# Transformer block with pooling, latent attention, memory attention and mixture of experts

A Trainium2 kernel in Tile, and a series of changes to it. Each change is traced through the code, then its result is given.

The trunk normalises 512 tokens, projects them into a pooling branch, a causal latent-attention branch with rotary keys and a memory-attention branch, gates and merges the three, and routes each token to two of 32 experts. Most trunk matmuls split both operands into a float32r high part and a low remainder and accumulate three products in PSUM. `Stream` brings trunk weights in by DMA to three `r` slots, splits them into three `wh` and `wl` slots with ScalarE plus the vector engine or GpSimd, and loads three chunks beyond those already split. Every SBUF or PSUM buffer is a tile with a tag and a fixed number of slots; generated semaphore waits order tracked reads and writes between engines, and a slot passes on after its tile's last access. The trunk is issued under `tc.manual_schedule()`; the experts follow in pairs, with an overflow loop guarded by `flag`.

## The inputs

The reference program's inputs, by name, type and shape:

~~~text
x: float32 [1, 512, 1024]
mem: float32 [1, 256, 1024]
positions: int32 [1, 512]
mix_norm_g: float32 [1, 1024]
w_in: float32 [1, 1024, 4800]
gate_b: float32 [1, 3, 1024]
q_norm_g: float32 [1, 384]
w_uq: float32 [1, 384, 1536]
kv_norm_g: float32 [1, 256]
w_uk: float32 [1, 256, 1024]
w_uv: float32 [1, 256, 1024]
pool_w: float32 [1, 4, 128, 128]
pool_scale: float32 [1, 512]
mem_norm_g: float32 [1, 1024]
w_mem_kv: float32 [1, 1024, 1024]
w_br_pool: float32 [1, 512, 1024]
w_br_mla: float32 [1, 1024, 1024]
w_br_mem: float32 [1, 512, 1024]
w_out: float32 [1, 1024, 1024]
ffn_norm_g: float32 [1, 1024]
w_router_group: float32 [1, 1024, 4]
b_router_group: float32 [1, 4]
w_router_expert: float32 [1, 1024, 32]
b_router_expert: float32 [1, 32]
w_gate_e: float32 [1, 32, 1024, 256]
w_up_e: float32 [1, 32, 1024, 256]
w_down_e: float32 [1, 32, 256, 1024]
final_norm_g: float32 [1024]
~~~

## The kernel

This version passes the check below.

~~~python
from contextlib import ExitStack
import numpy as np
import concourse.bass as bass
import concourse.tile as tile
from concourse import mybir
from concourse._compat import with_exitstack
F32 = mybir.dt.float32
F32R = mybir.dt.float32r
BF16 = mybir.dt.bfloat16
I32 = mybir.dt.int32
AF = mybir.ActivationFunctionType
OP = mybir.AluOpType
AX = mybir.AxisListType.X
PSUM = bass.MemoryType.PSUM
DRAM = bass.MemoryType.DRAM
T = 512
D = 1024
MEM = 256
KD = 8
HEADS = 8
XHEADS = 4
WINDOWS = (2, 4, 8, 16)
NG = 4
EPG = 8
NE = 32
DE = 256
CAP = 64
EPS = 1e-6
BIG = 1024.0
NEG = -1e30
PE_PAIRS = 4
C_IDENT, C_ONES, C_IOTA1, C_TOKS, C_IO4, C_IO32 = 0, 128, 256, 384, 512, 516
C_TOKID, C_TILE, C_INVF, C_SGN, C_CNT, C_END = 548, 552, 556, 557, 558, 622
B_IDENT, B_ONES, B_MASK, B_TRI = 0, 128, 256, 384
P_MIX, P_MEM, P_Q, P_KV, P_PS, P_GB, P_FFN, P_END = 0, 8, 16, 19, 21, 25, 49, 57
@with_exitstack
def trunk_and_moe(ctx, tc, a, out):
    nc = tc.nc
    v, s, g, pe = nc.vector, nc.scalar, nc.gpsimd, nc.tensor
    def pool(name, **kw):
        return tc.tile_pool(name=name, bufs=1, reuse_waits="tile", **kw)
    opened = []
    class Scope:
        def __init__(self, name, **kw):
            self.cm = pool(name, **kw)
            self.p = self.cm.__enter__()
            opened.append(self)
        def close(self):
            self.cm.__exit__(None, None, None)
            opened.remove(self)
    cst = Scope("cst").p
    U = Scope("u").p
    G2s = Scope("g2")
    G2 = G2s.p
    G1s = Scope("g1", side="right")
    G1 = G1s.p
    dram = Scope("dram", space=DRAM).p
    PAs = Scope("pa", space=PSUM)
    PA = PAs.p
    n = [0]
    def nm(b):
        n[0] += 1
        return f"{b}{n[0]}"
    def ut(dt=F32, shape=(128, 512)):
        return U.tile(list(shape), dt, tag="u", name=nm("u"), bufs=25)
    def gt(dt=F32, shape=(128, 512)):
        return G1.tile(list(shape), dt, tag="g", name=nm("g"), bufs=36)
    def mt(dt=F32, shape=(128, 512)):
        return G2.tile(list(shape), dt, tag="m", name=nm("m"), bufs=6)
    def rt(dt=F32, shape=(128, 1024)):
        return U.tile(list(shape), dt, tag="r", name=nm("r"), bufs=3)
    def bank(p, tag, bufs, shape=(128, 512)):
        return p.tile(list(shape), F32, tag=tag, name=nm(tag), bufs=bufs)
    def mmb():
        return bank(PA, "mm", 4)
    K = cst.tile([128, C_END], F32, name="K")
    PR = cst.tile([128, P_END], F32, name="PR")
    KB = cst.tile([128, 512], BF16, name="KB")
    ident = K[:, C_IDENT:C_IDENT + 128]
    ones = K[:, C_ONES:C_ONES + 128]
    eps = cst.tile([128, 1], F32, name="eps")
    wr = cst.tile([128, KD, 36], F32, name="wr")
    brb = cst.tile([128, 36], F32, name="brb")
    sync = nc.sync
    def sub_lo(lo, x, hi, eng):
        eng.tensor_tensor(lo, x, hi.bitcast(F32), op=OP.subtract)
    def split(hi, lo, x, eng=None, scale=None):
        if scale is None:
            s.copy(hi, x)
            sub_lo(lo, x, hi, eng or v)
        else:
            s.activation(hi, x, AF.Copy, scale=scale)
            v.scalar_tensor_tensor(lo, x, scale, hi.bitcast(F32), op0=OP.mult, op1=OP.subtract)
    def rsqrt(dst, ms, inv):
        s.activation(dst, ms, AF.Sqrt, bias=eps[:, 0:1], scale=inv)
        v.reciprocal(dst, dst)
    chunks = [("w_in", c, 1024) for c in range(6)]
    chunks += [("pool_w", None, 512)] + [("w_in", c, 1024) for c in range(6, 10)]
    chunks += [("w_mk", c, 1024) for c in range(4)] + [("w_mv", c, 1024) for c in range(4)]
    chunks += [("w_in", c, 1024) for c in range(10, 14)]
    chunks += [("w_in", 14 + b * 8 + d, 1024) for b in (1, 0, 2) for d in range(KD)]
    chunks += [("w_bpm", d, 1024) for d in range(KD)]
    chunks += [("w_r_", 0, 384), ("w_v", 0, 512), ("w_qk", 0, 640)]
    for h in range(HEADS):
        if h + 1 < HEADS:
            chunks.append(("w_qk", h + 1, 640))
        if h < 6:
            chunks.append(("w_v", (h + 1) // 2, 512) if h % 2 else ("w_r_", h // 2 + 1, 384))
    chunks += [("w_bl", d, 1024) for d in range(KD)] + [("w_o", d, 1024) for d in range(KD)]
    LD = 3
    class Stream:
        raw, done, at = {}, {}, 0
        nload = nsplit = 0
        def load(self, upto):
            while self.nload < min(upto, len(chunks)):
                name, i, cols = chunks[self.nload]
                r = rt()
                sync.dma_start(r[:, :cols], a[name] if i is None else a[name][i])
                self.raw[self.nload] = r
                self.nload += 1
        def split(self, upto):
            while self.nsplit < min(upto, len(chunks)):
                c = self.nsplit
                cols = chunks[c][2]
                r = self.raw.pop(c)
                hi = G2.tile([128, 1024], F32R, tag="wh", name=nm("wh"), bufs=3)
                lo = G2.tile([128, 1024], F32R, tag="wl", name=nm("wl"), bufs=3)
                s.copy(hi[:, :cols], r[:, :cols])
                sub_lo(lo[:, :cols], r[:, :cols], hi[:, :cols], v if c % 3 == 0 else g)
                self.done[c] = (hi, lo)
                self.nsplit += 1
        def use(self, name, i, ahead=1):
            c = self.at
            assert chunks[c][:2] == (name, i), (chunks[c], name, i)
            self.at += 1
            self.split(c + 1 + ahead)
            self.load(self.nsplit + LD)
            return self.done.pop(c)
    WS = Stream()
    def mm3(ps, terms, start=True, stop=True):
        m = len(terms)
        for i, (lh, ll, rh, rl) in enumerate(terms):
            pe.matmul(ps, lhsT=lh, rhs=rh, start=start and i == 0, stop=False)
            pe.matmul(ps, lhsT=lh, rhs=rl, start=False, stop=False)
        for i, (lh, ll, rh, rl) in enumerate(terms):
            pe.matmul(ps, lhsT=ll, rhs=rh, start=False, stop=stop and i == m - 1)
    def kterms(w, rhs, n=KD, base=0):
        return [(w[0][:, (base + k) * 128:(base + k + 1) * 128], w[1][:, (base + k) * 128:(base + k + 1) * 128], rhs[k][0], rhs[k][1])
                for k in range(n)]
    late = []
    def defer(n, f):
        late.append([n, f])
    def tick():
        for e in late:
            e[0] -= 1
        for e in [e for e in late if e[0] <= 0]:
            late.remove(e)
            e[1]()
    order = tc.manual_schedule()
    order.__enter__()
    sync.dma_start(PR, a["params"])
    g.memset(eps, EPS)
    xs, acc, acc2 = [], None, None
    sqs = []
    for k in range(KD):
        xr = mt()
        sync.dma_start(xr, a["xT"][:, k])
        if k == 0:
            WS.load(1)
        if k == 4:
            WS.load(2)
        h, l = ut(F32R), ut(F32R)
        gk = PR[:, P_MIX + k:P_MIX + k + 1]
        split(h, l, xr, scale=gk)
        if k == 0:
            WS.split(1)
        xs.append((h, l))
        sq = gt()
        if k % 2:
            s.activation(sq, xr, AF.Square)
            if acc is None:
                acc = sq
            else:
                v.tensor_tensor(acc, acc, sq, op=OP.add)
        else:
            g.tensor_tensor(sq, xr, xr, op=OP.mult)
            if acc2 is None:
                acc2 = sq
            else:
                sqs.append(sq)
    sync.dma_start(K, a["consts"])
    for sq in sqs:
        v.tensor_tensor(acc2, acc2, sq, op=OP.add)
    v.tensor_tensor(acc, acc, acc2, op=OP.add)
    rx = gt()
    def unit(name, i, rhs):
        w = WS.use(name, i)
        ps = mmb()
        mm3(ps, kterms(w, rhs))
        tick()
        return ps
    def inproj(c):
        return unit("w_in", c, xs)
    def scaled(ps, alloc, eng=None):
        z = alloc()
        v.tensor_tensor(z, ps, rx, op=OP.mult)
        return z
    def latent_start(pss):
        zs = [scaled(ps, gt) for ps in pss]
        sq = []
        for z in zs:
            q = mt()
            s.activation(q, z, AF.Square)
            sq.append(q)
        return zs, sq
    def latent_end(st, gcol, res):
        zs, sq = st
        ps = mmb()
        for i, q in enumerate(sq):
            pe.matmul(ps, lhsT=ones, rhs=q, start=i == 0, stop=i == len(sq) - 1)
        r = mt()
        rsqrt(r, ps, 1.0 / (128 * len(zs)))
        for i, z in enumerate(zs):
            v.scalar_tensor_tensor(z, z, PR[:, gcol + i:gcol + i + 1], r, op0=OP.mult, op1=OP.mult)
            h, l = gt(F32R), gt(F32R)
            split(h, l, z, g)
            res.append((h, l))
    p0 = inproj(0)
    p1 = inproj(1)
    ps = mmb()
    pe.matmul(ps, lhsT=ones, rhs=acc, start=True, stop=True)
    rsqrt(rx, ps, 1.0 / D)
    kb = mt()
    sync.dma_start(kb, a["consts_b"])
    s.copy(KB, kb)
    sync.dma_start(wr, a["w_r"])
    sync.dma_start(brb, a["b_r"].broadcast_to([128, 36]))
    ckv, cq = [], []
    p2 = inproj(2)
    lkv = latent_start((p0, p1))
    p3 = inproj(3)
    p4 = inproj(4)
    latent_end(lkv, P_KV, ckv)
    lq = latent_start((p2, p3, p4))
    pos = mt(I32)
    sync.dma_start(pos, a["positions"].broadcast_to([128, T]))
    ang = gt()
    v.tensor_copy(ang, pos)
    v.tensor_scalar(ang, ang, K[:, C_INVF:C_INVF + 1], None, op0=OP.mult)
    TWO_PI = 2.0 * np.pi
    c1 = 6.28125
    c2 = 2029.0 / 2 ** 20
    c3 = float(TWO_PI - c1 - c2)
    MAGIC = 12582912.0
    PI_LO = 3.1415925
    sgn = K[:, C_SGN:C_SGN + 1]
    tabs = []
    def table(quarter):
        t, m = gt(), mt()
        v.tensor_scalar(m, ang, 1.0 / TWO_PI, 0.25 * quarter, op0=OP.mult, op1=OP.add)
        v.tensor_scalar(m, m, MAGIC, -MAGIC, op0=OP.add, op1=OP.add)
        v.scalar_tensor_tensor(t, m, -c1, ang, op0=OP.mult, op1=OP.add)
        v.scalar_tensor_tensor(t, m, -c2, t, op0=OP.mult, op1=OP.add)
        v.scalar_tensor_tensor(t, m, -c3, t, op0=OP.mult, op1=OP.add)
        v.tensor_scalar(t, t, float(np.pi / 2) * quarter, PI_LO, op0=OP.add, op1=OP.min)
        v.tensor_scalar(t, t, -PI_LO, None, op0=OP.max)
        s.activation(t, t, AF.Sin)
        tabs.append(t)
    table(1)
    table(0)
    cos, sin = tabs
    v.tensor_scalar(sin, sin, sgn, None, op0=OP.mult)
    def rope_a(src):
        x, b = mt(), mt()
        for q in range(4):
            o = (q ^ 1) * 32
            s.copy(b[q * 32:(q + 1) * 32], src[o:o + 32])
        v.tensor_tensor(x, src, cos, op=OP.mult)
        g.tensor_tensor(b, b, sin, op=OP.mult)
        g.tensor_tensor(x, x, b, op=OP.add)
        return x
    p5 = inproj(5)
    latent_end(lq, P_Q, cq)
    kr = scaled(p5, mt)
    K2, kl = gt(F32R), gt(F32R)
    split(K2, kl, rope_a(kr))
    ms = []
    macc = [None]
    def mem_prep(k2):
        mr = mt(F32, (128, 2, MEM))
        sync.dma_start(mr, a["memT"][:, 2 * k2:2 * k2 + 2])
        h, l = ut(F32R, (128, 2, MEM)), ut(F32R, (128, 2, MEM))
        for j in range(2):
            split(h[:, j], l[:, j], mr[:, j], scale=PR[:, P_MEM + 2 * k2 + j:P_MEM + 2 * k2 + j + 1])
            ms.append((h[:, j], l[:, j]))
        sq = mt()
        s.activation(sq, mr.rearrange("p a b -> p (a b)"), AF.Square)
        if macc[0] is None:
            macc[0] = sq
        else:
            g.tensor_tensor(macc[0], macc[0], sq, op=OP.add)
    yp = [None] * 4
    pw = WS.use("pool_w", None)
    for gi, w in enumerate(WINDOWS):
        u = scaled(inproj(6 + gi), mt)
        cur = u
        d = 1
        while d < w:
            nx = mt()
            v.tensor_tensor(nx[:, d:], cur[:, d:], cur[:, :T - d], op=OP.add)
            g.tensor_copy(nx[:, :d], cur[:, :d])
            cur = nx
            d *= 2
        e = w - 1
        v.tensor_tensor(cur[:, :e], cur[:, :e], K[:, C_CNT + 16 * gi:C_CNT + 16 * gi + e], op=OP.mult)
        v.scalar_tensor_tensor(cur, cur, 1.0 / w, u, op0=OP.mult, op1=OP.subtract)
        h, l = mt(F32R), mt(F32R)
        split(h, l, cur, g)
        def mix(gi=gi, h=h, l=l):
            ps = mmb()
            sl = slice(gi * 128, (gi + 1) * 128)
            mm3(ps, [(pw[0][:, sl], pw[1][:, sl], h, l)])
            yh, yl = gt(F32R), gt(F32R)
            split(yh, yl, ps, scale=PR[:, P_PS + gi:P_PS + gi + 1])
            yp[gi] = (yh, yl)
        defer(1, mix)
        mem_prep(gi)
    g.tensor_tensor(macc[0][:, :MEM], macc[0][:, :MEM], macc[0][:, MEM:], op=OP.add)
    rm = gt()
    rmp = cst.tile([128, 2], F32, name="rmp")
    def mem_norm():
        st = mmb()
        pe.matmul(st[:, :MEM], lhsT=ones, rhs=macc[0][:, :MEM], start=True, stop=True)
        rsqrt(rm[:, :MEM], st[:, :MEM], 1.0 / D)
        st = mmb()
        for j in range(2):
            pe.matmul(st[:, j:j + 1], lhsT=macc[0][:, j * 128:(j + 1) * 128], rhs=ones[:, 0:1], start=True, stop=True)
        rsqrt(rmp, st[:, 0:2], 1.0 / D)
    km = []
    for h_ in range(XHEADS):
        w = WS.use("w_mk", h_)
        ps = mmb()
        mm3(ps[:, :MEM], kterms(w, ms))
        if h_ == 0:
            tick()
            mem_norm()
        t = mt()
        v.tensor_tensor(t[:, :MEM], ps[:, :MEM], rm[:, :MEM], op=OP.mult)
        kk = gt(F32R)
        split(kk[:, :MEM], kk[:, MEM:], t[:, :MEM])
        km.append(kk)
    vps = [mmb(), mmb()]
    for c in range(4):
        w = WS.use("w_mv", c)
        for j in range(2):
            js = slice(j * 128, (j + 1) * 128)
            mm3(vps[j], [(ms[2 * c + i][0][:, js], ms[2 * c + i][1][:, js], w[0][:, i * 512:(i + 1) * 512], w[1][:, i * 512:(i + 1) * 512])
                         for i in range(2)], start=c == 0, stop=c == 3)
    vm = []
    for j in range(2):
        h, l = gt(F32R), gt(F32R)
        split(h, l, vps[j], scale=rmp[:, j:j + 1])
        vm.append((h, l))
    xq = []
    for h_ in range(XHEADS):
        z = scaled(inproj(10 + h_), mt)
        h, l = ut(F32R), ut(F32R)
        split(h, l, z, scale=128.0 ** -0.5)
        xq.append((h, l))
    def softmax(S, w):
        st4 = cst.tile([128, 4], F32, tag="st4", name=nm("st4"), bufs=6)
        v.reduce_max(st4[:, 0:1], S[:, :w], axis=AX, negate=True)
        P = mt()
        s.activation(P[:, :w], S[:, :w], AF.Exp, bias=st4[:, 0:1], accum_out=st4[:, 1:2])
        def finish():
            v.reciprocal(st4[:, 2:3], st4[:, 1:2])
            g.tensor_scalar(P[:, :w], P[:, :w], st4[:, 2:3], 1.0, op0=OP.mult, op1=OP.mult)
        return P, finish
    def ptile():
        return G2.tile([128, 1664], F32R, tag="pt", name=nm("pt"), bufs=2)
    G1big = cst.tile([128, KD, T], F32, tag="acc", name="g1big", bufs=1)
    gates = [[None] * KD for _ in range(3)]
    gext = []
    def gate_alloc(b, d):
        if b == 1:
            return G1big[:, d]
        if b == 0 or d == 0:
            return ut()
        if d <= 5:
            return gt()
        if not gext:
            gext.append(ptile())
        return gext[0][:, (d - 6) * 512:(d - 5) * 512].bitcast(F32)
    sig = []
    def gate_units():
        for b in (1, 0, 2):
            for d in range(KD):
                w = WS.use("w_in", 14 + b * 8 + d)
                ps = mmb()
                tm = kterms(w, xs)
                for k, (lh, ll, rh, rl) in enumerate(tm):
                    pe.matmul(ps, lhsT=lh, rhs=rh, start=k == 0, stop=False)
                    pe.matmul(ps, lhsT=lh, rhs=rl, start=False, stop=False)
                    if k == 5:
                        yield
                for k, (lh, ll, rh, rl) in enumerate(tm):
                    pe.matmul(ps, lhsT=ll, rhs=rh, start=False, stop=k == KD - 1)
                t = gate_alloc(b, d)
                v.tensor_tensor(t, ps, rx, op=OP.mult)
                gates[b][d] = t
                c = P_GB + b * 8 + d
                f = (lambda t=t, c=c: s.activation(t, t, AF.Sigmoid, bias=PR[:, c:c + 1]))
                if sig is not None and mem_busy[0]:
                    sig.append(f)
                else:
                    f()
                yield
    mem_busy = [True]
    GU = gate_units()
    def fill():
        next(GU, None)
        tick()
    zero = rt()
    g.memset(zero, 0.0)
    Y = dram.tile([2 * T, D], F32, name="Y")
    for i in range(8):
        sync.dma_start(Y[i * 128:(i + 1) * 128], zero)
    ym = []
    for h_ in range(XHEADS):
        qh, ql = xq[h_]
        ph, pl = ptile(), ptile()
        Ps = []
        for i in range(4):
            S = bank(PA, "s", 2)
            qs = slice(i * 128, (i + 1) * 128)
            mm3(S[:, :MEM], [(qh[:, qs], ql[:, qs], km[h_][:, :MEM], km[h_][:, MEM:])])
            P, fin = softmax(S, MEM)
            Ps.append(P)
            defer(1, fin)
            if i % 2:
                fill()
        for i in range(4):
            qs = slice(i * 128, (i + 1) * 128)
            tp = bank(PA, "tp", 2, (128, 4, 128))
            for j in range(2):
                pe.transpose(tp[:, j], Ps[i][:, j * 128:(j + 1) * 128], ident)
            dh = ph[:, :1024].rearrange("p (j q) -> p j q", j=2)[:, :, qs]
            dl = pl[:, :1024].rearrange("p (j q) -> p j q", j=2)[:, :, qs]
            split(dh, dl, tp[:, 0:2])
            if i % 2:
                fill()
        ps = mmb()
        hs = slice(h_ * 128, (h_ + 1) * 128)
        mm3(ps, [(vm[j][0][:, hs], vm[j][1][:, hs], ph[:, j * T:(j + 1) * T], pl[:, j * T:(j + 1) * T]) for j in range(2)])
        h, l = gt(F32R), gt(F32R)
        split(h, l, ps)
        ym.append((h, l))
        fill()
    mem_busy[0] = False
    for f in sig:
        f()
    for _ in GU:
        tick()
    part = gates[0]
    for d in range(KD):
        w = WS.use("w_bpm", d)
        res = []
        for j, y in enumerate((yp, ym)):
            ps = mmb()
            mm3(ps, kterms(w, y, 4, 4 * j))
            res.append(ps)
        v.tensor_tensor(part[d], res[0], part[d], op=OP.mult)
        v.tensor_tensor(gates[2][d], res[1], gates[2][d], op=OP.mult)
        g.tensor_tensor(part[d], part[d], gates[2][d], op=OP.add)
        gates[2][d] = None
    scale = 192.0 ** -0.5
    Q2, V, QK, PT, yb = {}, {}, {}, {}, [None] * HEADS
    def proj_r(p):
        w = WS.use("w_r_", p)
        ps = mmb()
        mm3(ps, kterms(w, cq, 3))
        x, b = mt(), mt()
        for q in range(4):
            o = (q ^ 1) * 32
            s.copy(b[q * 32:(q + 1) * 32], ps[o:o + 32])
        v.tensor_tensor(x, ps, cos, op=OP.mult)
        g.tensor_tensor(b, b, sin, op=OP.mult)
        g.tensor_tensor(x, x, b, op=OP.add)
        Q2[p] = [gt(F32R), gt(F32R)]
        def rest():
            A, B = Q2[p]
            s.activation(A[0:64], x[0:64], AF.Copy, scale=scale)
            s.activation(B[64:128], x[64:128], AF.Copy, scale=scale)
            v.scalar_tensor_tensor(A[64:128], x[0:64], scale, A[0:64].bitcast(F32), op0=OP.mult, op1=OP.subtract)
            v.scalar_tensor_tensor(B[0:64], x[64:128], scale, B[64:128].bitcast(F32), op0=OP.mult, op1=OP.subtract)
        defer(3, rest)
    def proj_v(p, half, w):
        if half == 0:
            V[p] = []
        ps = mmb().rearrange("p (a b) -> p a b", a=2)
        for i in range(2):
            ts_ = slice((2 * half + i) * 128, (2 * half + i + 1) * 128)
            mm3(ps[:, i], [(ckv[k][0][:, ts_], ckv[k][1][:, ts_], w[0][:, k * 256:(k + 1) * 256], w[1][:, k * 256:(k + 1) * 256])
                           for k in range(2)])
        h, l = ut(F32R, (128, 2, 256)), ut(F32R, (128, 2, 256))
        split(h, l, ps)
        V[p] += [(h[:, 0], l[:, 0]), (h[:, 1], l[:, 1])]
    def proj_q(h_):
        w = WS.use("w_qk", h_)
        ps = mmb()
        mm3(ps, kterms(w, cq, 3))
        qh, ql = ut(F32R), ut(F32R)
        split(qh, ql, ps, scale=scale)
        QK[h_] = [qh, ql, w]
    def proj_k(h_):
        w = QK[h_].pop()
        ps = mmb()
        mm3(ps, kterms(w, ckv, 2, 3))
        kh, kl_ = ut(F32R), ut(F32R)
        split(kh, kl_, ps)
        QK[h_] += [kh, kl_]
    def scores(h_, i):
        qh, ql, kh, kl_ = QK[h_]
        A = Q2[h_ // 2][h_ % 2]
        rb = slice((h_ % 2) * 64, (h_ % 2) * 64 + 64)
        w = (i + 1) * 128
        qs = slice(i * 128, w)
        S = bank(PA, "s", 2)
        mm3(S[:, :w], [(qh[:, qs], ql[:, qs], kh[:, :w], kl_[:, :w])], stop=False)
        pe.matmul(S[:, :w], lhsT=A[:, qs], rhs=K2[:, :w], start=False, stop=False)
        pe.matmul(S[:, :w], lhsT=A[rb, qs], rhs=kl[rb, :w], start=False, stop=False)
        pe.matmul(S[:, i * 128:w], lhsT=KB[:, 0:128], rhs=KB[:, B_MASK:B_MASK + 128], start=False, stop=True)
        P, fin = softmax(S, w)
        PT[h_, i] = P
        defer(1, fin)
    def trans(h_, i):
        P = PT.pop((h_, i))
        if i == 3:
            PT[h_] = (ptile(), ptile())
        ph, pl = PT[h_]
        tp = bank(PA, "tp", 2, (128, 4, 128))
        for j in range(i + 1):
            pe.transpose(tp[:, j], P[:, j * 128:(j + 1) * 128], ident)
        split(score_blocks(ph, i), score_blocks(pl, i), tp[:, :i + 1])
    def mix_v(h_):
        ph, pl = PT.pop(h_)
        vv = V[h_ // 2]
        ps = mmb()
        hs = slice((h_ % 2) * 128, (h_ % 2) * 128 + 128)
        for j in range(4):
            o, wd_ = 512 * j, T - j * 128
            mm3(ps[:, j * 128:], [(vv[j][0][:, hs], vv[j][1][:, hs], ph[:, o:o + wd_], pl[:, o:o + wd_])], start=j == 0, stop=j == 3)
        h, l = gt(F32R), gt(F32R)
        split(h, l, ps)
        yb[h_] = (h, l)
    proj_r(0)
    tick()
    w = WS.use("w_v", 0)
    proj_v(0, 0, w)
    tick()
    proj_v(0, 1, w)
    tick()
    proj_q(0)
    tick()
    proj_k(0)
    tick()
    bl = {}
    def lat(d, ks, stop=False):
        if d not in bl:
            bl[d] = (WS.use("w_bl", d, 0 if d == 2 else 1), mmb())
        w, ps = bl[d]
        tm = [(w[0][:, k * 128:(k + 1) * 128], w[1][:, k * 128:(k + 1) * 128], yb[k][0], yb[k][1]) for k in ks]
        mm3(ps, tm, start=ks[0] == 0, stop=stop)
    for h_ in range(HEADS):
        last = h_ == HEADS - 1
        scores(h_, 3)
        tick()
        if h_:
            trans(h_ - 1, 0)
        if last:
            lat(0, [0, 1, 2, 3])
        else:
            proj_q(h_ + 1)
        tick()
        if h_:
            mix_v(h_ - 1)
            tick()
        scores(h_, 2)
        tick()
        if last:
            lat(0, [4, 5])
        else:
            proj_k(h_ + 1)
        tick()
        trans(h_, 3)
        scores(h_, 1)
        tick()
        if last:
            lat(0, [6])
            lat(1, [0, 1])
        elif h_ < 6:
            p = h_ // 2 + 1
            if h_ % 2:
                w = WS.use("w_v", p)
                proj_v(p, 0, w)
            else:
                proj_r(p)
        tick()
        trans(h_, 2)
        scores(h_, 0)
        tick()
        if last:
            lat(1, [2, 3, 4])
        elif h_ < 6 and h_ % 2:
            proj_v(p, 1, w)
        tick()
        trans(h_, 1)
    tick()
    lat(1, [5, 6])
    trans(7, 0)
    lat(2, [0, 1, 2])
    mix_v(7)
    lat(2, [3, 4, 5, 6])
    merged = []
    mx = []
    def merge(d):
        ps = bl[d][1]
        t = mt()
        v.tensor_tensor(t, ps, G1big[:, d], op=OP.mult)
        g.tensor_tensor(t, t, part[d], op=OP.add)
        if d < 4:
            h, l = ut(F32R), ut(F32R)
        elif d == 4:
            h, l = ut(F32R), mt(F32R)
        else:
            if not mx:
                mx.extend([ptile(), ptile()])
            h, l = (e[:, (d - 5) * 512:(d - 4) * 512] for e in mx)
        split(h, l, t)
        merged.append((h, l))
    for d in range(3):
        lat(d, [7], stop=True)
        if d == 0:
            WS.split(WS.at + 1)
        merge(d)
    for d in range(3, KD):
        lat(d, list(range(KD)), stop=True)
        merge(d)
    G1s.close()
    W1 = Scope("w1", side="right").p
    W = {}
    def load_expert(e):
        p, q, b = (W1, "a", 3) if e % 5 < 3 else (W2, "b", 2)
        gu = p.tile([128, KD, 2 * DE], F32, tag="gu" + q, name=nm("gu"), bufs=b)
        wd = p.tile([128, 2, D], F32, tag="wd" + q, name=nm("wd"), bufs=b)
        sync.dma_start(gu, a["w_e"][e, :, 0:4096].rearrange("p (k f) -> p k f", k=KD))
        sync.dma_start(wd, a["w_e"][e, :, 4096:6144].rearrange("p (k f) -> p k f", k=2))
        W[e] = (gu, wd)
    X2 = []
    ssum = None
    def o_unit(d, ks):
        if d not in bl:
            bl[d] = (WS.use("w_o", d), (mmb() if d < 2 else bank(PB, "mm", 2)))
        w, ps = bl[d]
        tm = kterms(w, merged)
        if ks == 0:
            for k in range(5):
                pe.matmul(ps, lhsT=tm[k][0], rhs=tm[k][2], start=k == 0, stop=False)
                pe.matmul(ps, lhsT=tm[k][0], rhs=tm[k][3], start=False, stop=False)
        else:
            for k in range(5, KD):
                pe.matmul(ps, lhsT=tm[k][0], rhs=tm[k][2], start=False, stop=False)
                pe.matmul(ps, lhsT=tm[k][0], rhs=tm[k][3], start=False, stop=False)
            for k in range(KD):
                pe.matmul(ps, lhsT=tm[k][1], rhs=tm[k][2], start=False, stop=k == KD - 1)
    def o_post(d, xr, xg):
        for t in range(4):
            pe.matmul(lgs[t][:, 0:36], lhsT=xg[:, t * 128:(t + 1) * 128], rhs=wr[:, d], start=d == 0, stop=d == KD - 1)
        tp = bank(PB, "tr", 2, (128, 4, 128))
        for t in range(4):
            pe.transpose(tp[:, t], xg[:, t * 128:(t + 1) * 128], ident)
        h, l = ut(F32R, (128, 4, 128)), ut(F32R, (128, 4, 128))
        split(h, l, tp)
        X2.append((h, l))
        tp = bank(PB, "tr", 2, (128, 4, 128))
        for t in range(4):
            pe.transpose(tp[:, t], xr[:, t * 128:(t + 1) * 128], ident)
        s.copy(ACC[:, :, d], tp)
    bl.clear()
    ACC = cst.tile([128, 4, KD, 128], F32, tag="acc", name="ACC", bufs=1)
    PAs.close()
    PBs = Scope("pb", space=PSUM)
    PB = PBs.p
    mmb = lambda: bank(PB, "mm", 2)
    lgs = [bank(PB, "lg", 4, (128, 64)) for _ in range(4)]
    pend = None
    for d in range(KD):
        xr = mt()
        sync.dma_start(xr, a["xT"][:, d])
        o_unit(d, 0)
        if pend:
            o_post(*pend)
        o_unit(d, 1)
        v.tensor_tensor(xr, bl[d][1], xr, op=OP.add)
        xg = mt()
        s.activation(xg, xr, AF.Copy, scale=PR[:, P_FFN + d:P_FFN + d + 1])
        sq = mt()
        if d == KD - 1:
            s.activation(sq, xr, AF.Square)
        else:
            g.tensor_tensor(sq, xr, xr, op=OP.mult)
        if ssum is None:
            ssum = sq
        else:
            (v if d == KD - 1 else g).tensor_tensor(ssum, ssum, sq, op=OP.add)
        pend = (d, xr, xg)
        if 1 <= d <= 3:
            load_expert(d - 1)
    o_post(*pend)
    st = mmb()
    for t in range(4):
        pe.matmul(st[:, t:t + 1], lhsT=ssum[:, t * 128:(t + 1) * 128], rhs=ones[:, 0:1], start=True, stop=True)
    G2s.close()
    W2 = Scope("w2").p
    load_expert(3)
    load_expert(4)
    r2 = cst.tile([128, 4], F32, name="r2")
    rsqrt(r2, st[:, 0:4], 1.0 / D)
    R1 = ut(F32, (128, 4, 128))
    L = R1[:, :, 0:36]
    for t in range(4):
        v.scalar_tensor_tensor(L[:, t], lgs[t][:, 0:36], r2[:, t:t + 1], brb, op0=OP.mult, op1=OP.add)
    sm = cst.tile([128, 16, 4], F32, name="sm")
    def bc(x, *shape):
        while len(x.shape) < len(shape):
            x = x.unsqueeze(len(x.shape))
        return x.broadcast_to(list(shape))
    def row(c, w):
        return K[:, c:c + w].unsqueeze(1).broadcast_to([128, 4, w])
    def first_max(dst, x, tmp, mx, ix, c, w):
        v.tensor_reduce(mx, x, axis=AX, op=OP.max)
        v.tensor_tensor(tmp, x, bc(mx, 128, 4, w), op=OP.is_equal)
        v.scalar_tensor_tensor(tmp, tmp, -100.0, row(c, w), op0=OP.mult, op1=OP.add)
        v.tensor_reduce(ix, tmp, axis=AX, op=OP.min)
        v.tensor_tensor(dst, tmp, bc(ix, 128, 4, w), op=OP.is_equal)
    R2 = ut(F32, (128, 4, 128))
    Lg = L[:, :, 0:4]
    og = R2[:, :, 0:4]
    tg = R2[:, :, 4:8]
    first_max(og, Lg, tg, sm[:, 0], sm[:, 1], C_IO4, 4)
    pen = R2[:, :, 8:12]
    v.tensor_scalar(pen, og, -1.0, 1e30, op0=OP.add, op1=OP.mult)
    Le = R2[:, :, 32:64]
    v.tensor_tensor(Le.rearrange("p t (a b) -> p t a b", a=4), L[:, :, 4:36].rearrange("p t (a b) -> p t a b", a=4),
                    pen.unsqueeze(3).broadcast_to([128, 4, 4, 8]), op=OP.add)
    A1 = R2[:, :, 64:96]
    A2 = R2[:, :, 96:128]
    t32 = R1[:, :, 64:96]
    first_max(A1, Le, t32, sm[:, 2], sm[:, 3], C_IO32, 32)
    v.scalar_tensor_tensor(Le, A1, NEG, Le, op0=OP.mult, op1=OP.add)
    first_max(A2, Le, t32, sm[:, 4], sm[:, 5], C_IO32, 32)
    Ab = ut(BF16, (128, 4, 32))
    v.tensor_tensor(Ab, A1, A2, op=OP.add)
    cps = bank(PB, "mm", 2, (128, 4, 32))
    for t in range(4):
        for j in range(t):
            pe.matmul(cps[:, t], lhsT=KB[:, B_ONES:B_ONES + 128], rhs=Ab[:, j], start=j == 0, stop=False)
        pe.matmul(cps[:, t], lhsT=KB[:, B_TRI:B_TRI + 128], rhs=Ab[:, t], start=t == 0, stop=True)
    code = cst.tile([128, 4, NE], F32, name="code")
    v.scalar_tensor_tensor(code, cps, 1.0, Ab, op0=OP.add, op1=OP.mult)
    t4 = R1[:, :, 36:40]
    v.tensor_tensor(t4, Lg, bc(sm[:, 0], 128, 4, 4), op=OP.subtract)
    s.activation(t4, t4, AF.Exp)
    v.tensor_reduce(sm[:, 6], t4, axis=AX, op=OP.add)
    v.tensor_tensor(sm[:, 7], sm[:, 4], sm[:, 2], op=OP.subtract)
    s.activation(sm[:, 8], sm[:, 7], AF.Exp)
    v.scalar_tensor_tensor(sm[:, 9], sm[:, 8], 1.0, sm[:, 6], op0=OP.add, op1=OP.mult)
    v.reciprocal(sm[:, 10], sm[:, 9])
    v.tensor_tensor(sm[:, 11], sm[:, 10], sm[:, 8], op=OP.mult)
    Wd = R1[:, :, 96:128]
    v.tensor_tensor(t32, A1, bc(sm[:, 10], 128, 4, 32), op=OP.mult)
    v.tensor_tensor(Wd, A2, bc(sm[:, 11], 128, 4, 32), op=OP.mult)
    v.tensor_tensor(Wd, Wd, t32, op=OP.add)
    tok = K[:, C_TOKID:C_TOKID + 4]
    Rw = ut(F32, (128, 4, 32))
    v.tensor_scalar(sm[:, 12], tok, -BIG, None, op0=OP.add)
    v.tensor_tensor(t32, A1, A2, op=OP.add)
    v.tensor_tensor(Rw, t32, bc(sm[:, 12], 128, 4, 32), op=OP.mult)
    v.scalar_tensor_tensor(Rw, A2, float(T), Rw, op0=OP.mult, op1=OP.add)
    INF = cst.tile([128, 4, NE // 2, 10], F32R, name="INF")
    I6 = INF[:, :, :, 0:6].rearrange("p t a (b c) -> p t a b c", b=2)
    def pairs(x):
        return x.rearrange("p t (a b) -> p t a b", b=2)
    v.tensor_copy(I6[:, :, :, :, 0], pairs(Rw))
    v.tensor_copy(I6[:, :, :, :, 1], pairs(Wd))
    v.tensor_tensor(I6[:, :, :, :, 2], pairs(Wd), I6[:, :, :, :, 1].bitcast(F32), op=OP.subtract)
    v.tensor_copy(INF[:, :, :, 6], bc(tok, 128, 4, 16))
    v.tensor_copy(INF[:, :, :, 7], bc(r2, 128, 4, 16))
    v.tensor_tensor(INF[:, :, :, 8], bc(r2, 128, 4, 16), INF[:, :, :, 7].bitcast(F32), op=OP.subtract)
    v.tensor_copy(INF[:, :, :, 9], bc(tok, 128, 4, 16))
    mps = bank(PB, "mm", 2, (128, 32))
    for t in range(4):
        pe.matmul(mps, lhsT=KB[:, B_ONES:B_ONES + 128], rhs=Ab[:, t], start=t == 0, stop=t == 3)
    v.reduce_max(sm[:, 13, 0:1], mps, axis=AX)
    flag = cst.tile([128, 1], I32, name="flag")
    v.tensor_scalar(flag, sm[:, 13, 0:1], float(CAP), None, op0=OP.is_gt)
    order.__exit__(None, None, None)
    PBs.close()
    PC = Scope("pc", space=PSUM).p
    iota = K[:, C_IOTA1:C_IOTA1 + 128].rearrange("p (a b) -> p a b", a=2).unsqueeze(1).broadcast_to([128, 4, 2, CAP])
    toks = K[:, C_TOKS:C_TOKS + 128].unsqueeze(1).broadcast_to([128, 4, 128])
    def pair(cd, inf, wts, scatter):
        P = ut(F32R, (128, 4, 2, CAP))
        v.tensor_tensor(P, iota, cd.unsqueeze(3).broadcast_to([128, 4, 2, CAP]), op=OP.is_equal)
        P2 = P.rearrange("p t a b -> p t (a b)")
        ips = bank(PC, "inf", 1, (128, 10))
        for t in range(4):
            pe.matmul(ips, lhsT=P2[:, t], rhs=inf[:, t], start=t == 0, stop=t == 3)
        it = cst.tile([128, 16], F32, tag="it", name=nm("it"), bufs=2)
        v.tensor_copy(it[:, 0:10], ips)
        v.tensor_tensor(it[:, 12:13], it[:, 7:8], it[:, 8:9], op=OP.add)
        for b in range(2):
            r = slice(b * 64, b * 64 + 64)
            v.tensor_tensor(it[r, 13:14], it[r, 3 * b + 1:3 * b + 2], it[r, 3 * b + 2:3 * b + 3], op=OP.add)
        rs, wt = it[:, 12:13], it[:, 13:14]
        if scatter:
            ix = cst.tile([128, 1], I32, tag="ix", name=nm("ix"), bufs=2)
            for b in range(2):
                r = slice(b * 64, b * 64 + 64)
                v.tensor_scalar(ix[r], it[r, 3 * b:3 * b + 1], BIG, None, op0=OP.add)
        xe = []
        for c in range(2):
            ps = bank(PC, "xe", 2, (128, 4, 128))
            for j in range(4):
                h, l = X2[4 * c + j]
                for t in range(4):
                    pe.matmul(ps[:, j], lhsT=h[:, t], rhs=P2[:, t], start=t == 0, stop=False)
                    pe.matmul(ps[:, j], lhsT=l[:, t], rhs=P2[:, t], start=False, stop=t == 3)
            x = ut(F32, (128, 4, 128))
            s.copy(x, ps)
            xe.append(x)
        gu = bank(PC, "gu", 1)
        for k in range(KD):
            for b in range(2):
                r = slice(b * 64, b * 64 + 64)
                pe.matmul(gu[r], lhsT=xe[k // 4][:, k % 4, r], rhs=wts[b][0][:, k], start=k == 0, stop=k == KD - 1)
        aa = ut()
        s.activation(aa[:, 0:256], gu[:, 0:256], AF.Silu, scale=rs)
        v.scalar_tensor_tensor(aa[:, 0:256], gu[:, 256:512], rs, aa[:, 0:256], op0=OP.mult, op1=OP.mult)
        tp = bank(PC, "at", 1, (128, 2, 128))
        for j in range(2):
            pe.transpose(tp[:, j], aa[:, j * 128:(j + 1) * 128], ident)
        aT = aa[:, 256:512].rearrange("p (a b) -> p a b", a=2)
        s.copy(aT, tp)
        yp_ = []
        for hf in range(2):
            y = bank(PC, "y", 2)
            for k in range(2):
                for b in range(2):
                    r = slice(b * 64, b * 64 + 64)
                    pe.matmul(y[r], lhsT=aT[:, k, r], rhs=wts[b][1][:, k, hf * 512:(hf + 1) * 512], start=k == 0, stop=k == 1)
            yp_.append(y)
        if scatter:
            ys = rt()
            s.activation(ys[:, 0:512], yp_[0], AF.Copy, scale=wt)
            v.tensor_scalar(ys[:, 512:1024], yp_[1], wt, None, op0=OP.mult)
            g.indirect_dma_start(out=Y[:, :], out_offset=bass.IndirectOffsetOnAxis(ap=ix[:, :1], axis=0),
                                 in_=ys, in_offset=None, bounds_check=2 * T - 1, oob_is_err=False)
            return
        yh, yl = rt(F32R), rt(F32R)
        for hf in range(2):
            hs = slice(hf * 512, (hf + 1) * 512)
            s.activation(yh[:, hs], yp_[hf], AF.Copy, scale=wt)
            v.scalar_tensor_tensor(yl[:, hs], yp_[hf], wt, yh[:, hs].bitcast(F32), op0=OP.mult, op1=OP.subtract)
        tk = cst.tile([128, 4], F32, tag="tk", name=nm("tk"), bufs=2)
        v.tensor_scalar(tk, K[:, C_TILE:C_TILE + 4], it[:, 6:7], -1.0, op0=OP.subtract, op1=OP.mult)
        PT = ut(F32R, (128, 4, 128))
        v.tensor_tensor(PT, toks, tk.unsqueeze(2).broadcast_to([128, 4, 128]), op=OP.is_equal)
        for t in range(4):
            for hf in range(2):
                hs = slice(hf * 512, (hf + 1) * 512)
                cb = bank(PC, "cb", 1)
                pe.matmul(cb, lhsT=PT[:, t], rhs=yh[:, hs], start=True, stop=False)
                pe.matmul(cb, lhsT=PT[:, t], rhs=yl[:, hs], start=False, stop=True)
                dst = ACC[:, t].rearrange("p a b -> p (a b)")[:, hs]
                v.tensor_tensor(dst, dst, cb, op=OP.add)
    NP = NE // 2
    for p in range(NP):
        pair(code[:, :, 2 * p:2 * p + 2], INF[:, :, p], [W.pop(2 * p), W.pop(2 * p + 1)], p < NP - PE_PAIRS)
        for e in (2 * p + 5, 2 * p + 6):
            if e < NE:
                load_expert(e)
        if p == NP - PE_PAIRS:
            for t in range(4):
                for b in range(2):
                    yt = rt()
                    nc.sync.dma_start(yt, Y[b * T + t * 128:b * T + (t + 1) * 128])
                    dst = ACC[:, t].rearrange("p a b -> p (a b)")
                    g.tensor_tensor(dst, dst, yt, op=OP.add)
    with tc.If(nc.values_load(flag[0:1, 0:1], min_val=0, max_val=1) > 0):
        cdd = dram.tile([NP, 128, 4, 2], F32, name="cdd")
        ind = dram.tile([NP, 128, 4, 10], F32, name="ind")
        for t in range(4):
            nc.sync.dma_start(cdd[:, :, t].rearrange("a p b -> p a b"), pairs(code)[:, t])
            nc.sync.dma_start(ind[:, :, t].rearrange("a p b -> p a b"), INF[:, t].bitcast(F32))
        with tc.For_i(0, NP, 1) as p:
            cd = ut(F32, (128, 4, 2))
            nc.sync.dma_start(cd, cdd[bass.ds(p, 1)].rearrange("a p t b -> p (a t) b"))
            fr = ut(F32, (128, 4, 10))
            nc.sync.dma_start(fr, ind[bass.ds(p, 1)].rearrange("a p t b -> p (a t) b"))
            inf = ut(F32R, (128, 4, 10))
            v.tensor_copy(inf, fr)
            wts = []
            for b in range(2):
                gu = W1.tile([128, KD, 2 * DE], F32, tag="gua", name=nm("gu"), bufs=3)
                wd = W1.tile([128, 2, D], F32, tag="wda", name=nm("wd"), bufs=3)
                src = a["w_e"].rearrange("(q two) p f -> q two p f", two=2)[bass.ds(p, 1), b].rearrange("a p f -> p (a f)")
                nc.sync.dma_start(gu, src[:, 0:4096].rearrange("p (k f) -> p k f", k=KD))
                nc.sync.dma_start(wd, src[:, 4096:6144].rearrange("p (k f) -> p k f", k=2))
                wts.append((gu, wd))
            with tc.For_i(1, T // CAP, 1):
                v.tensor_scalar(cd, cd, -float(CAP), None, op0=OP.add)
                pair(cd, inf, wts, False)
    gf = rt()
    nc.sync.dma_start(gf, a["final_g"].broadcast_to([128, D]))
    fs = cst.tile([128, 8], F32, name="fs")
    for t in range(4):
        x = ACC[:, t].rearrange("p a b -> p (a b)")
        junk = rt()
        s.activation(junk, x, AF.Square, accum_out=fs[:, 2 * t:2 * t + 1])
        rsqrt(fs[:, 2 * t + 1:2 * t + 2], fs[:, 2 * t:2 * t + 1], 1.0 / D)
        v.scalar_tensor_tensor(x, x, fs[:, 2 * t + 1:2 * t + 2], gf, op0=OP.mult, op1=OP.mult)
        nc.sync.dma_start(out[0, t * 128:(t + 1) * 128], x)
    while opened:
        opened[-1].close()
def score_blocks(t, i):
    b = t[:, 128 * i:128 * i + 128]
    return bass.AP(tensor=b.tensor, offset=b.offset, ap=[list(b.ap[0]), [384, i + 1], [1, 128]])
def layout(i):
    f = lambda x: np.ascontiguousarray(x)
    c = np.zeros((128, C_END), np.float32)
    ar = np.arange(128)
    c[:, C_IDENT:C_IDENT + 128] = np.eye(128)
    c[:, C_ONES:C_ONES + 128] = 1.0
    b = np.concatenate([np.eye(128), np.ones((128, 128)), np.where(ar[None, :] > ar[:, None], NEG, 0.0),
                        ar[:, None] < ar[None, :]], axis=1).astype(np.float32)
    c[:, C_IOTA1:C_IOTA1 + 128] = np.tile(np.arange(1, CAP + 1), 2)
    c[:, C_TOKS:C_TOKS + 128] = np.arange(128)
    c[:, C_TILE:C_TILE + 4] = 128 * np.arange(4)
    c[:, C_IO4:C_IO4 + 4] = np.arange(4)
    c[:, C_IO32:C_IO32 + 32] = np.arange(32)
    c[:, C_TOKID:C_TOKID + 4] = ar[:, None] + 128 * np.arange(4)
    half = np.arange(0, 64, 2, dtype=np.float32) / np.float32(64)
    invf = np.float32(1.0) / (np.float32(10000.0) ** half).astype(np.float32)
    c[:, C_INVF] = np.tile(invf, 4)
    c[:, C_SGN] = np.tile(np.repeat(np.array([-1.0, 1.0]), 32), 2)
    for gi, w in enumerate(WINDOWS):
        c[:, C_CNT + 16 * gi:C_CNT + 16 * (gi + 1)] = np.float32(w) / np.minimum(np.arange(16) + 1, w).astype(np.float32)
    def cols(x, m):
        return x.reshape(m, 128).T
    p = np.concatenate([cols(i["mix_norm_g"], 8), cols(i["mem_norm_g"], 8), cols(i["q_norm_g"], 3), cols(i["kv_norm_g"], 2),
                        cols(i["pool_scale"], 4), cols(i["gate_b"], 24), cols(i["ffn_norm_g"], 8)], axis=1)
    def ktile(w):
        return w.reshape(-1, 128, w.shape[1]).transpose(1, 0, 2)
    def mtiles(w, m):
        k = w.shape[0] // 128
        return f(w.reshape(k, 128, m, 128).transpose(2, 1, 0, 3).reshape(m, 128, k * 128))
    w = i["w_in"][0]
    rope = w[:, 1152:1216]
    order = np.concatenate([w[:, 896:1152], w[:, 512:896], rope, rope, w[:, 0:512], w[:, 1216:]], axis=1)
    wq = i["w_uq"][0].reshape(3, 128, 4, 2, 192)
    wqn = wq[..., :128].transpose(2, 3, 1, 0, 4).reshape(HEADS, 128, 384)
    wuk = i["w_uk"][0].reshape(2, 128, HEADS, 128).transpose(2, 1, 0, 3).reshape(HEADS, 128, 256)
    wuv = i["w_uv"][0].reshape(2, 128, 4, 256).transpose(2, 1, 0, 3).reshape(4, 128, 512)
    wmk = i["w_mem_kv"][0]
    gu = np.concatenate([i["w_gate_e"][0].reshape(NE, KD, 128, DE), i["w_up_e"][0].reshape(NE, KD, 128, DE)], axis=3)
    gu = gu.transpose(0, 2, 1, 3).reshape(NE, 128, 4096)
    wd = i["w_down_e"][0].reshape(NE, 2, 128, D).transpose(0, 2, 1, 3).reshape(NE, 128, 2048)
    return {
        "consts": c,
        "consts_b": f(b),
        "params": f(p),
        "xT": f(i["x"][0].T.reshape(KD, 128, T).transpose(1, 0, 2)),
        "memT": f(i["mem"][0].T.reshape(KD, 128, MEM).transpose(1, 0, 2)),
        "positions": f(i["positions"].reshape(1, T)),
        "w_in": mtiles(order, 38),
        "pool_w": f(i["pool_w"][0].transpose(1, 0, 2).reshape(128, 512)),
        "w_mk": mtiles(wmk[:, :512], 4),
        "w_mv": f(wmk[:, 512:].reshape(4, 2, 128, 512).transpose(0, 2, 1, 3).reshape(4, 128, 1024)),
        "w_qk": f(np.concatenate([wqn, wuk], axis=2)),
        "w_r_": f(wq[..., 128:].transpose(2, 1, 0, 3, 4).reshape(4, 128, 384)),
        "w_v": f(wuv),
        "w_bpm": f(np.concatenate([mtiles(i["w_br_pool"][0], 8), mtiles(i["w_br_mem"][0], 8)], axis=2)),
        "w_bl": mtiles(i["w_br_mla"][0], 8),
        "w_o": mtiles(i["w_out"][0], 8),
        "w_r": f(np.concatenate([ktile(i["w_router_group"][0]), ktile(i["w_router_expert"][0])], axis=2)),
        "b_r": f(np.concatenate([i["b_router_group"][0], i["b_router_expert"][0]]).reshape(1, 36)),
        "w_e": f(np.concatenate([gu, wd], axis=2)),
        "final_g": f(i["final_norm_g"].reshape(1, D)),
    }
def kernel(**inputs):
    import concourse.bacc as bacc
    from concourse.bass_utils import run_bass_kernel_spmd
    arrays = layout({k: np.asarray(x) for k, x in inputs.items()})
    nc = bacc.Bacc("TRN2", target_bir_lowering=False, num_devices=1)
    aps = {k: nc.dram_tensor(f"in_{k}", x.shape, mybir.dt.from_np(x.dtype), kind="ExternalInput").ap() for k, x in arrays.items()}
    out = nc.dram_tensor("out_0_dram", (1, T, D), F32, kind="ExternalOutput").ap()
    with tile.TileContext(nc) as tc:
        trunk_and_moe(tc, aps, out)
    r = run_bass_kernel_spmd(nc, [{f"in_{k}": x for k, x in arrays.items()}], core_ids=[0])
    return r.results[0]["out_0_dram"]
~~~

## The check

Each version is built for the chip and then run in the instruction-level simulator with its race detector on. The run must end, and the outputs must be finite and agree with the reference within bounds. A version can fail by a data race (a PSUM bank conflict among them), a semaphore race, a deadlock, NaN or inf, wrong values, a read of memory that it has not written, or a refusal by the build. The simulator fills memory that was never written with NaN and refuses most reads of bytes that still belong to an earlier tile. Tile gives a tile its slot at its first write; tiles of one tag take their slots in the order in which the code first writes them, while other ready work may be reordered; a deadlock over slots is found when the kernel is built.

## Change 1, to the kernel above

~~~diff
--- before.py
+++ after.py
@@ -257,13 +257,14 @@
     tabs = []
     def table(quarter):
         t, m = gt(), mt()
-        v.tensor_scalar(m, ang, 1.0 / TWO_PI, 0.25 * quarter, op0=OP.mult, op1=OP.add)
-        v.tensor_scalar(m, m, MAGIC, -MAGIC, op0=OP.add, op1=OP.add)
+        g.tensor_scalar(m, ang, 1.0 / TWO_PI, 0.25 * quarter, op0=OP.mult, op1=OP.add)
+        g.tensor_scalar(m, m, MAGIC, -MAGIC, op0=OP.add, op1=OP.add)
         v.scalar_tensor_tensor(t, m, -c1, ang, op0=OP.mult, op1=OP.add)
         v.scalar_tensor_tensor(t, m, -c2, t, op0=OP.mult, op1=OP.add)
         v.scalar_tensor_tensor(t, m, -c3, t, op0=OP.mult, op1=OP.add)
-        v.tensor_scalar(t, t, float(np.pi / 2) * quarter, PI_LO, op0=OP.add, op1=OP.min)
-        v.tensor_scalar(t, t, -PI_LO, None, op0=OP.max)
+        if quarter:
+            g.tensor_scalar(t, t, float(np.pi / 2), 0.0, op0=OP.add, op1=OP.add)
+        g.tensor_scalar(t, t, PI_LO, -PI_LO, op0=OP.min, op1=OP.max)
         s.activation(t, t, AF.Sin)
         tabs.append(t)
     table(1)
@@ -800,7 +801,7 @@
     v.tensor_copy(INF[:, :, :, 9], bc(tok, 128, 4, 16))
     mps = bank(PB, "mm", 2, (128, 32))
     for t in range(4):
-        pe.matmul(mps, lhsT=KB[:, B_ONES:B_ONES + 128], rhs=Ab[:, t], start=t == 0, stop=t == 3)
+        pe.matmul(mps, lhsT=KB[:, C_ONES:C_ONES + 128], rhs=Ab[:, t], start=t == 0, stop=t == 3)
     v.reduce_max(sm[:, 13, 0:1], mps, axis=AX)
     flag = cst.tile([128, 1], I32, name="flag")
     v.tensor_scalar(flag, sm[:, 13, 0:1], float(CAP), None, op0=OP.is_gt)
~~~

The first two and the final clamping steps of `table` move from the vector engine to GpSimd with the shift and clamp regrouped, and the `mps` matmul indexes `KB` by `C_ONES`. Two things are to be checked: whether the regrouped steps still give `AF.Sin` the same reduced angle within `PI_LO`, and whether `KB[:, C_ONES:C_ONES + 128]` is the all-ones block that the count behind `flag` requires.

`MAGIC` is 12582912.0, which is 1.5 times 2^23, where neighbouring fp32 numbers differ by 1. The Trainium skill's page "GPSIMD Engine Reference" says that the ordinary elementwise path computes in fp32, so adding and subtracting `MAGIC` on GpSimd leaves `m` a whole number. GpSimd writes `m`, three vector `scalar_tensor_tensor` steps read it, and `t` goes back to GpSimd; each hand-over is a tracked write and read of one tile, so a generated wait orders it. For `quarter` 1, `t` gains pi/2 and then 0.0. For `quarter` 0 the skipped addend was `float(np.pi / 2) * quarter`, zero. The min with `PI_LO` still precedes the max with `-PI_LO`, so `AF.Sin` receives the same angle.

`C_ONES` is 128 and `B_ONES` is 128. `layout` concatenates `np.eye(128)` and then `np.ones((128, 128))`, so columns 128 to 255 of `KB` are ones after `s.copy(KB, kb)`. Four matmuls, started at `t == 0` and stopped at `t == 3`, count all 512 tokens, and `flag` compares true counts with 64.

Verdict: it passes the check.

Result: the version passed the check.

## Change 2, to the kernel above

~~~diff
--- before.py
+++ after.py
@@ -420,11 +420,11 @@
     def fill():
         next(GU, None)
         tick()
-    zero = rt()
+    zero = mt()
     g.memset(zero, 0.0)
     Y = dram.tile([2 * T, D], F32, name="Y")
     for i in range(8):
-        sync.dma_start(Y[i * 128:(i + 1) * 128], zero)
+        sync.dma_start(Y[i * 128:(i + 1) * 128].rearrange("p (a b) -> p a b", a=2), zero.unsqueeze(1).broadcast_to([128, 2, 512]))
     ym = []
     for h_ in range(XHEADS):
         qh, ql = xq[h_]
@@ -456,6 +456,50 @@
         split(h, l, ps)
         ym.append((h, l))
         fill()
+    sgn = K[:, C_SGN:C_SGN + 1]
+    ang = gt()
+    TWO_PI = 2.0 * np.pi
+    c1 = 6.28125
+    c2 = 2029.0 / 2 ** 20
+    c3 = float(TWO_PI - c1 - c2)
+    MAGIC = 12582912.0
+    PI_LO = 3.1415925
+    def angles():
+        pos = mt(I32)
+        sync.dma_start(pos, a["positions"].broadcast_to([128, T]))
+        v.tensor_copy(ang, pos)
+        v.tensor_scalar(ang, ang, K[:, C_INVF:C_INVF + 1], None, op0=OP.mult)
+    def table(quarter):
+        t, m = gt(), mt()
+        v.tensor_scalar(m, ang, 1.0 / TWO_PI, 0.25 * quarter, op0=OP.mult, op1=OP.add)
+        v.tensor_scalar(m, m, MAGIC, -MAGIC, op0=OP.add, op1=OP.add)
+        v.scalar_tensor_tensor(t, m, -c1, ang, op0=OP.mult, op1=OP.add)
+        v.scalar_tensor_tensor(t, m, -c2, t, op0=OP.mult, op1=OP.add)
+        v.scalar_tensor_tensor(t, m, -c3, t, op0=OP.mult, op1=OP.add)
+        v.tensor_scalar(t, t, float(np.pi / 2) * quarter, PI_LO, op0=OP.add, op1=OP.min)
+        v.tensor_scalar(t, t, -PI_LO, None, op0=OP.max)
+        return t
+    def swap(src):
+        b = mt()
+        for q in range(4):
+            o = (q ^ 1) * 32
+            s.copy(b[q * 32:(q + 1) * 32], src[o:o + 32])
+        return b
+    angles()
+    fill()
+    cos = table(1)
+    fill()
+    sin = table(0)
+    fill()
+    s.activation(cos, cos, AF.Sin)
+    s.activation(sin, sin, AF.Sin)
+    v.tensor_scalar(sin, sin, sgn, None, op0=OP.mult)
+    b = swap(kr)
+    v.tensor_tensor(kr, kr, cos, op=OP.mult)
+    v.tensor_tensor(b, b, sin, op=OP.mult)
+    v.tensor_tensor(kr, kr, b, op=OP.add)
+    K2, kl = gt(F32R), gt(F32R)
+    split(K2, kl, kr)
     mem_busy[0] = False
     for f in sig:
         f()
@@ -479,10 +523,7 @@
         w = WS.use("w_r_", p)
         ps = mmb()
         mm3(ps, kterms(w, cq, 3))
-        x, b = mt(), mt()
-        for q in range(4):
-            o = (q ^ 1) * 32
-            s.copy(b[q * 32:(q + 1) * 32], ps[o:o + 32])
+        x, b = mt(), swap(ps)
         v.tensor_tensor(x, ps, cos, op=OP.mult)
         g.tensor_tensor(b, b, sin, op=OP.mult)
         g.tensor_tensor(x, x, b, op=OP.add)
@@ -627,7 +668,7 @@
         ps = bl[d][1]
         t = mt()
         v.tensor_tensor(t, ps, G1big[:, d], op=OP.mult)
-        g.tensor_tensor(t, t, part[d], op=OP.add)
+        v.tensor_tensor(t, t, part[d], op=OP.add)
         if d < 4:
             h, l = ut(F32R), ut(F32R)
         elif d == 4:
@@ -636,7 +677,7 @@
             if not mx:
                 mx.extend([ptile(), ptile()])
             h, l = (e[:, (d - 5) * 512:(d - 4) * 512] for e in mx)
-        split(h, l, t)
+        split(h, l, t, v if d == KD - 1 else g)
         merged.append((h, l))
     for d in range(3):
         lat(d, [7], stop=True)
~~~

A second rotary computation, with new `cos`, `sin`, `K2` and `kl`, follows the memory heads; `zero` becomes a broadcast `m` tile, and `merge` exchanges engines. Two things are to be checked: whether tag `m`'s six slots suffice while `kr` stays live through the windows and memory heads, and whether tag `g`'s 36 slots hold the new tables and keys beside the other live tiles.

`kr` keeps one `m` slot from `scaled(p5, mt)` to the last `split(K2, kl, kr)`. A window's sums need `kr`, `macc[0]`, `u`, `cur`, `nx`: five. Its `mem_prep` needs `kr`, `macc[0]`, `h`, `l`, `mr`, `sq`: six, and the mix that frees `h` and `l` is issued before the next `u`. The first memory head needs `kr`, `zero` and four `P`: six. `zero` is freed by its eight stores; the Trainium skill's page "DMA: Bandwidth & Descriptors" allows a source to repeat. The new section needs `kr`, `pos`, two `m` and `b`: five. Six slots suffice.

In tag `g`, the first `ang`, `cos`, `sin`, `K2` and `kl` have no reader beyond their own section, so their slots return. After the new section there live `rx` 1, `ckv` 4, `cq` 6, `yp` 8, `ym` 8, new `cos` and `sin` 2, `K2` and `kl` 2: 31. The 23 fills finish the eight `b == 1` gates, in `G1big`, and three `b == 0` gates, which use `ut()`, so none takes a `gt()` slot. Then `b == 2` takes five `gt()` tiles: 36 of 36.

In `merge`, tracked accesses of `t` and `h` order the exchanged engines.

Verdict: it passes the check.

Result: the version passed the check.

## Change 3, to the kernel above

~~~diff
--- before.py
+++ after.py
@@ -257,8 +257,8 @@
     tabs = []
     def table(quarter):
         t, m = gt(), mt()
-        v.tensor_scalar(m, ang, 1.0 / TWO_PI, 0.25 * quarter, op0=OP.mult, op1=OP.add)
-        v.tensor_scalar(m, m, MAGIC, -MAGIC, op0=OP.add, op1=OP.add)
+        g.tensor_scalar(m, ang, 1.0 / TWO_PI, 0.25 * quarter, op0=OP.mult, op1=OP.add)
+        g.tensor_scalar(m, m, MAGIC, -MAGIC, op0=OP.add, op1=OP.add)
         v.scalar_tensor_tensor(t, m, -c1, ang, op0=OP.mult, op1=OP.add)
         v.scalar_tensor_tensor(t, m, -c2, t, op0=OP.mult, op1=OP.add)
         v.scalar_tensor_tensor(t, m, -c3, t, op0=OP.mult, op1=OP.add)
@@ -567,7 +567,7 @@
     bl = {}
     def lat(d, ks, stop=False):
         if d not in bl:
-            bl[d] = (WS.use("w_bl", d, 0 if d == 2 else 1), mmb())
+            bl[d] = (WS.use("w_bl", d), mmb())
         w, ps = bl[d]
         tm = [(w[0][:, k * 128:(k + 1) * 128], w[1][:, k * 128:(k + 1) * 128], yb[k][0], yb[k][1]) for k in ks]
         mm3(ps, tm, start=ks[0] == 0, stop=stop)
~~~

The first two operations of `table` move to GpSimd, and `lat` now calls `WS.use` with its default look-ahead for every `d`. Two things are to be checked: whether `m` is rounded to a whole number of turns before the vector engine reads it, and whether `wh` and `wl` can supply the split issued at `d == 2` while earlier weights still await `yb[7]`.

GpSimd adds and subtracts `MAGIC`, 12582912.0, in fp32, as the Trainium skill's page "GPSIMD Engine Reference" states for its elementwise path. Spacing there is 1, so `m` is whole, and a generated wait holds the vector `scalar_tensor_tensor` until it is written. This place holds.

Tag `wh` has 3 slots. In the last head `lat(0, ...)` and `lat(1, ...)` use `w_bl` 0 and 1, and the look-ahead of 1 has by then split `w_bl` 2. All three stay held: `w_bl` 0 and 1 still await their `[7]` terms, and `w_bl` 2 all its terms. `lat(2, [0, 1, 2])` now calls `self.split(c + 1 + ahead)` with `ahead` 1, so ScalarE meets `s.copy(hi[:, :cols], r[:, :cols])` for `w_bl` 3, a fourth `wh` tile.

The first slot to return is that of `w_bl` 0, after `lat(0, [7], stop=True)`. Those matmuls read `yb[7]`, whose high part is an `s.copy` in `mix_v(7)`, next in the code. Under `tc.manual_schedule()` that copy stands on ScalarE behind the blocked one. The copy waits for the slot, the slot for `yb[7]`, and `yb[7]` for the copy.

Verdict: it deadlocks.

Result: the version deadlocked.

~~~text
DeadlockException: Deadlock detected!
Tile r794_3824 (needed by I-3825, InstDMACopy from kernel.py::118) is waiting for a slot of tag 'r' of pool 'u' (bufs=3); all of that tag's slots are held by r738_3564, r768_3688, r784_3768.
Tile wh792_3820 (needed by I-3822, InstTensorCopy from kernel.py::128) is waiting for a slot of tag 'wh' of pool 'g2' (bufs=3); all of that tag's slots are held by wh736_3560, wh766_3684, wh782_3764.
If the tiles on a line above must be live at the same time, raise bufs= for their tag or give some of them another tag.
  line 1008, in kernel: with tile.TileContext(nc) as tc:
~~~

## Change 4, to the kernel above

~~~diff
--- before.py
+++ after.py
@@ -126,7 +126,9 @@
                 hi = G2.tile([128, 1024], F32R, tag="wh", name=nm("wh"), bufs=3)
                 lo = G2.tile([128, 1024], F32R, tag="wl", name=nm("wl"), bufs=3)
                 s.copy(hi[:, :cols], r[:, :cols])
-                sub_lo(lo[:, :cols], r[:, :cols], hi[:, :cols], v if c % 3 == 0 else g)
+                name = chunks[c][0]
+                on_v = name in ("w_bl", "w_o") or c < 2 or (name in ("w_mk", "w_mv") and c % 2)
+                sub_lo(lo[:, :cols], r[:, :cols], hi[:, :cols], v if on_v else g)
                 self.done[c] = (hi, lo)
                 self.nsplit += 1
         def use(self, name, i, ahead=1):
~~~

`Stream.split` now chooses the engine for `sub_lo` by chunk name and index instead of by `c % 3`. Two things are to be checked: whether every `lo` is written correctly on its chosen engine before the matmuls read it, and whether the `r` slot needed by `g.memset(zero, 0.0)` is released by a `sub_lo` that does not sit behind that memset on GpSimd.

`sub_lo` reads `r` and `hi` and writes `lo`, all in SBUF, which both engines reach. `hi` comes from `s.copy`, and the matmuls read `lo`; tracked accesses give each a generated wait whichever engine is chosen. The values at the first place hold.

At `zero = rt()` the stream has used chunk 22, the last of `inproj(10)` to `inproj(13)`. `self.split(c + 1 + ahead)` has brought `nsplit` to 24, and `self.load(self.nsplit + LD)` has loaded up to 27. Chunks 24, 25 and 26 are loaded and unsplit: 3 of 3 `r` slots. `g.memset(zero, 0.0)` needs a fourth tile of that tag.

Chunk 24 is split in the first `fill()`, later in the code. Its name is `w_in` and 24 is not below 2, so `on_v` is false and its `sub_lo` goes to GpSimd; chunks 25 and 26 do the same. Under `tc.manual_schedule()` these stand on GpSimd behind the memset. The memset waits for an `r` slot, the slot for chunk 24's `sub_lo`, and that `sub_lo` for the memset. No slot returns.

Verdict: it deadlocks.

Result: the version deadlocked.

~~~text
DeadlockException: Deadlock detected!
Tile r243_1115 (needed by I-1116, InstMemset from kernel.py::426) is waiting for a slot of tag 'r' of pool 'u' (bufs=3); all of that tag's slots are held by r224_1007, r231_1044, r238_1081.
If the tiles on a line above must be live at the same time, raise bufs= for their tag or give some of them another tag.
  line 1010, in kernel: with tile.TileContext(nc) as tc:
~~~
